# A change to a kernel

A Trainium2 kernel in raw Bass. Each change is traced through the code before it is run; then its result is given, and at the end why.

## The inputs

From the reference program:

~~~python
D_MODEL = 1024
BATCH = 1
SEQ = 1024
DEPTH = 2
CHUNK = 64
D_MIX = D_MODEL
M_HEADS = 4
M_HEAD_DIM = 128
M_WIDTH = M_HEADS * M_HEAD_DIM
CONV_K = 4
A_HEADS = 8
A_KV_HEADS = 2
A_HEAD_DIM = 64
A_WIDTH = A_HEADS * A_HEAD_DIM
A_KV_WIDTH = A_KV_HEADS * A_HEAD_DIM
WINDOW = 128
WIN_CHUNKS = WINDOW // CHUNK
ROPE_THETA = 10000.0
D_FF = 4 * D_MODEL
EPS = 1e-6
SPLIT_SIZES = (M_WIDTH, M_WIDTH, M_WIDTH, M_HEADS, M_HEADS, M_WIDTH, A_WIDTH, A_KV_WIDTH, A_KV_WIDTH)
P_IN = sum(SPLIT_SIZES)
kernel_name = 'hymba_mlstm_swa_block'
_drawn_inputs = setup_inputs
def setup_inputs(seed: int = 0) -> dict:
    key = jax.random.key(seed)
    ks = jax.random.split(key, 16)
    f32 = jnp.float32
    x = jax.random.normal(ks[0], (BATCH, SEQ, D_MODEL), f32)
    norm1_g = 1.0 + 0.02 * jax.random.normal(ks[1], (DEPTH, D_MODEL), f32)
    w_in = jax.random.normal(ks[2], (DEPTH, D_MODEL, P_IN), f32) * D_MODEL ** -0.5
    conv_w = jax.random.normal(ks[3], (DEPTH, CONV_K, 2 * M_WIDTH), f32) * CONV_K ** -0.5
    conv_b = 0.02 * jax.random.normal(ks[4], (DEPTH, 2 * M_WIDTH), f32)
    i_bias = 0.1 * jax.random.normal(ks[5], (DEPTH, M_HEADS), f32)
    f_bias = jnp.broadcast_to(jnp.linspace(3.0, 6.0, M_HEADS, dtype=f32), (DEPTH, M_HEADS)) + 0.1 * jax.random.normal(ks[6], (DEPTH, M_HEADS), f32)
    gate_b = jnp.concatenate([i_bias, f_bias], axis=-1)
    mlstm_norm_g = 1.0 + 0.02 * jax.random.normal(ks[7], (DEPTH, M_WIDTH), f32)
    q_norm_g = 1.0 + 0.02 * jax.random.normal(ks[8], (DEPTH, A_HEAD_DIM), f32)
    k_norm_g = 1.0 + 0.02 * jax.random.normal(ks[9], (DEPTH, A_HEAD_DIM), f32)
    sinks = 0.5 * jax.random.normal(ks[10], (DEPTH, A_HEADS), f32)
    w_out = jax.random.normal(ks[11], (DEPTH, D_MIX, D_MODEL), f32) * D_MIX ** -0.5
    norm2_g = 1.0 + 0.02 * jax.random.normal(ks[12], (DEPTH, D_MODEL), f32)
    w_ff1 = jax.random.normal(ks[13], (DEPTH, D_MODEL, D_FF), f32) * D_MODEL ** -0.5
    w_ff2 = jax.random.normal(ks[14], (DEPTH, D_FF, D_MODEL), f32) * D_FF ** -0.5
    return {'x': x, 'norm1_g': norm1_g, 'w_in': w_in, 'conv_w': conv_w, 'conv_b': conv_b,
            'gate_b': gate_b, 'mlstm_norm_g': mlstm_norm_g, 'q_norm_g': q_norm_g, 'k_norm_g': k_norm_g,
            'sinks': sinks, 'w_out': w_out, 'norm2_g': norm2_g, 'w_ff1': w_ff1, 'w_ff2': w_ff2}
def setup_inputs(seed=0):
    import zlib
    import numpy as np
    out = dict(_drawn_inputs(seed))
    spreads = {}
    factors = {'norm1_g': 3.334,
     'conv_b': 6.906,
     'mlstm_norm_g': 5.852,
     'q_norm_g': 8.0,
     'k_norm_g': 8.0,
     'sinks': 8.0}
    for name, (base, spread) in spreads.items():
        noise = np.random.default_rng([zlib.crc32(name.encode()), seed]).standard_normal(out[name].shape)
        drawn = base * np.exp(spread * noise) if base else spread * noise
        out[name] = __import__('jax').numpy.asarray(drawn.astype(out[name].dtype))
    for name, factor in factors.items():
        out[name] = (out[name] * factor).astype(out[name].dtype)
    return out
~~~

## The kernel

This version passes the check below. Parts that the changes do not touch are left out, as marked.

~~~python
import math
from contextlib import ExitStack
import concourse.bass as bass
from concourse import mybir
F32 = mybir.dt.float32
F32R = mybir.dt.float32r
BF16 = mybir.dt.bfloat16
ALU = mybir.AluOpType
ACT = mybir.ActivationFunctionType
AX = mybir.AxisListType
P = 128
D = 1024
S = 1024
DEPTH = 2
NT = S // P
KT = D // P
MH = 4
AH, KVH, DH = 8, 2, 64
TAPS = 4
# ... lines 20 to 22 left out
UA, UB, UC, UF = 10, 12, 8, 4 * CH
U = UA + UB + UC
# ... lines 25 to 31 left out
RING = 4
def trunk_kernel(nc, x, wtoken, wstream, rows, norm_g, cols, rope, consts, selector, out):
    LN_KAPPA = math.log(4.0 * math.sqrt(P))
    es = ExitStack()
    with es:
# ... lines 37 to 64 left out
        qkT = qk_r("qkT", [P, NT, 2 * MH, P], F32)
        ring_r = Region(qk_r.at)
        raw = [ring_r(f"raw{s}", [P, 4 * GW], F32) for s in range(RING)]
# ... lines 68 to 73 left out
        whi = [br(f"whi{s}", [P, D], F32R) for s in range(RING)]
        br = Region(ahi1_at)
        wlo = [br(f"wlo{s}", [P, D], F32R) for s in range(RING)]
# ... lines 77 to 87 left out
        mgB, erB = [t[:, 0] for t in rwB], [t[:, 1] for t in rwB]
# ... lines 89 to 141 left out
        scl = tc("scl", [P, MH], F32)
# ... lines 143 to 154 left out
        qe = tr_("qe", [P, MH, P], F32)
# ... lines 156 to 213 left out
        s_raw = [sem(f"s_raw{s}") for s in range(RING)]
        w_hi, w_lo, w_more = sem("w_hi"), sem("w_lo"), sem("w_more")
        s_half, s_mult = sem("s_half"), sem("s_mult")
        n_ss, n_v, n_rs, n_y, n_tr, n_hi, n_lo = [sem(f"n_{n}") for n in ("ss", "v", "rs", "y", "tr", "hi", "lo")]
        s_spill = sem("s_spill")
        a_gN, a_ln, a_logf = [sem(f"a_{n}") for n in ("gN", "ln", "logf")]
        a_b, a_bN, a_aN, a_row, a_rz, a_max = [sem(f"a_{n}") for n in ("b", "bN", "aN", "row", "rz", "max")]
# ... lines 221 to 239 left out
        c_rin = [sem(f"c_rin{b}") for b in range(2)]
        c_st, c_kt, c_ks, c_p, c_wd, c_kw, c_scl = [sem(f"c_{n}") for n in ("st", "kt", "ks", "p", "wd", "kw", "scl")]
        c_num, c_kv, c_up, c_den, c_sq, c_rs, c_hn = [
# ... lines 243 to 269 left out
        ROW = (4, 5, 6, 7, 0, 1, 2, 3)
# ... lines 271 to 281 left out
        def out_raw(k):
            return rx[k - 4][:] if k in (4, 5) else raw[(1 + k if k < 4 else k - 5) % RING][:, 0:D]
        def out_split(eng, l, k):
            if k in (4, 6):
                eng.wait_ge(w_lo, l * U + (UA + UB + RING + {4: 1, 6: 2}[k]))
# ... lines 287 to 292 left out
        def _(sp):
            sp.dma_start(ident[:], consts[0]).then_inc(s_const, 16)
            def unit_a(l, n, slot):
                sp.wait_ge(w_lo, l * U + max(n + 1, RING))
                sp.dma_start(raw[slot][:], wtoken[l, n]).then_inc(s_raw[slot], 16)
            def unit(l, n, slot):
                sp.wait_ge(w_lo, l * U + (n + 1))
                k = n - (UA + UB)
                at = n - UA if k < 0 else UB + ROW[k]
                sp.dma_start(raw[slot][:, 0:D], wstream[l, at]).then_inc(s_raw[slot], 16)
            for l in range(DEPTH):
# ... lines 304 to 316 left out
                for n in range(RING, UA):
                    unit_a(l, n, n % RING)
# ... lines 319 to 325 left out
                for p in range(3):
                    unit(l, UA + p, (2 + p) % RING)
# ... lines 328 to 352 left out
                def unit_c(k):
                    out_split(sp, l, k - 6)
                    sp.dma_start(out_raw(k), wstream[l, UB + ROW[k]]).then_inc(s_raw[k - 5], 16)
                def load_b(j, last):
                    if not last:
# ... lines 358 to 364 left out
                        for k in range(3):
                            s = (2 + k) % RING
                            sp.wait_ge(w_lo, l * U + (j * 3 + k) + (UA + RING + 1))
# ... lines 368 to 372 left out
                    else:
                        for k in range(RING):
                            unit(l, UA + UB + k, (1 + k) % RING)
                    if last:
# ... lines 377 to 384 left out
                        for k in (4, 5):
                            sp.dma_start(rx[k - 4][:], wstream[l, UB + ROW[k]]).then_inc(s_par, 16)
# ... lines 387 to 399 left out
                def load_rows(i, p):
                    sp.dma_start(rwB[p][:], rowD[i].partition_broadcast(P)).then_inc(c_rin[p], 16)
# ... lines 402 to 436 left out
                sp.wait_ge(w_lo, l * U + (UA + UB + RING + 2))
# ... lines 438 to 519 left out
                def stream_2(g, residual):
                    if residual:
# ... lines 522 to 538 left out
                if l + 1 < DEPTH:
                    sp.wait_ge(n_y, (l * 2 + 2) * NT)
# ... lines 541 to 576 left out
        per_layer = [slotA[s] + slotB[s] + slotC[s] for s in range(RING)]
# ... lines 578 to 581 left out
        def unit_raw(n, more=False):
            _, _, c, w = MORE[n // 2] if more else BLOCK[n // 2]
            return raw[n % RING][:].rearrange("p (k c) -> p k c", c=GW)[:, :, c:c + w]
# ... lines 585 to 591 left out
        def _(act):
            def split_a(l, n):
                for m in ahead(n):
                    landed(act, l, m % RING, m // RING, 0)
                    nc.scalar.copy(unit_in(m, ahi, True), unit_raw(m, True))
                landed(act, l, n % RING, n // RING, 0)
# ... lines 598 to 623 left out
            for l in range(DEPTH):
# ... lines 625 to 663 left out
                nc.scalar.activation(gex[:], gab[:], ACT.Exp, scale=-1.0).then_inc(a_ln, 1)
                act.wait_ge(a_ln, l * 3 + 2)
                nc.scalar.activation(gln[:], gex[:], ACT.Ln, bias=1.0).then_inc(a_ln, 1)
                act.wait_ge(n_y, (l * 2 + 1) * NT)
# ... lines 668 to 683 left out
                def step_b(j, last):
# ... lines 685 to 691 left out
                    def ev_conv(x):
# ... lines 693 to 700 left out
                        nc.scalar.activation(acc[x % 2][:], ps[:, G + x % 2, :], ACT.Identity, bias=pcol[:, bass.ds(ct + 32, 1)],
                                             scale=pcol[:, bass.ds(ct * TAPS + 3, 1)]).then_inc(b_ev, 1)
                    def tanh_conv(x):
                        act.wait_ge(b_cv, V + (x + 1 + 1))
                        act.wait_ge(b_si, (l * 24 + j * 6) + (x + 1 - 2 + 2))
                        nc.scalar.activation(th[x % 2][:], acc[x % 2][:], ACT.Tanh, scale=0.5).then_inc(b_th, 1)
                    def tanh_gate(x):
                        act.wait_ge(b_g, H + (x + 1))
                        act.wait_ge(b_si, (l * 24 + j * 6) + (x + 1 - 2 + 2))
                        nc.scalar.activation(th[x % 2][:], ps[:, G + x % 2, :], ACT.Tanh, scale=0.5).then_inc(b_ev, 1)
# ... lines 711 to 730 left out
                    def split(k, jj):
                        s = (2 + k) % RING
# ... lines 733 to 774 left out
                def split_out(k):
                    if k in (4, 5):
                        act.wait_ge(s_par, l * 80 + 80)
                    else:
                        s = (1 + k if k < 4 else k - 5) % RING
                        landed(act, l, s, slotA[s] + slotB[s], k // 6)
                    nc.scalar.copy(woh[ROW[k]], out_raw(k)).then_inc(w_hi, 1)
# ... lines 782 to 973 left out
        def _(pool):
            pool.sem_inc(w_lo, RING)
            nc.gpsimd.memset(half[:], -0.5).then_inc(s_half, 1)
            pool.wait_ge(s_half, 1)
            def lo(l, n, slot, hi_ap, lo_ap):
                pool.wait_ge(w_hi, l * U + n + 1)
                nc.gpsimd.tensor_tensor(lo_ap, raw[slot][:, 0:D], hi_ap.bitcast(F32), ALU.subtract).then_inc(w_lo, 1)
            def scale(nb, t):
                pool.wait_ge(n_ss, nb * NT + (t + 2))
                alone(pool)
                nc.gpsimd.tensor_scalar(ssA[:, t:t + 1], ssA[:, t:t + 1], 1.0 / D, EPS, ALU.mult, ALU.add).then_inc(n_v, 1)
                pool.wait_ge(n_v, nb * NT + (t + 1))
                nc.gpsimd.tensor_tensor(rsA[:, t:t + 1], ssA[:, t:t + 1], half[:, 0:1], ALU.pow).then_inc(n_rs, 1)
# ... lines 987 to 991 left out
            def scales_and_units(nb, unit, more):
                scale(nb, 0); scale(nb, 1)
                more(0)
                for t in (2, 3, 4):
                    scale(nb, t)
                pool.wait_ge(w_lo, RING + 2)
                unit(2)
                scale(nb, 5)
                unit(3)
                for t in (6, 7):
                    scale(nb, t)
            for l in range(DEPTH):
                def tables(a, T, n):
                    pool.wait_ge(b_zq[a], n * 32 + 32)
                    pool.wait_ge(b_rc, T + 1)
                    for m in range(2):
                        g = rowp[:, m * DH:(m + 1) * DH].rearrange("p (a d) -> p a d", a=2)
                        cosb = ropeT[a][:, 0:32].unsqueeze(1).to_broadcast([P, 2, 32])
                        nc.gpsimd.tensor_tensor(gcs[a][:, m, 0, :].rearrange("p (a d) -> p a d", a=2), g, cosb, ALU.mult)
                        nc.gpsimd.tensor_tensor(gcs[a][:, m, 1, 0:32], rowp[:, m * DH + 32:m * DH + 64], ropeT[a][:, 64:96], ALU.mult)
                        e = nc.gpsimd.tensor_tensor(gcs[a][:, m, 1, 32:64], rowp[:, m * DH:m * DH + 32], ropeT[a][:, 32:64], ALU.mult)
                    e.then_inc(b_gt, 1)
                def swapped(a, T):
                    pool.wait_ge(b_gt, T + 1)
                    pool.wait_ge(b_add, T + 1)
                    for m, c0, nh in ((0, 0, AH), (1, 512, KVH)):
                        z3 = zq[a][:, c0:c0 + nh * DH].rearrange("p (h d) -> p h d", d=DH)
                        o3 = rsn[:, c0:c0 + nh * DH].rearrange("p (h d) -> p h d", d=DH)
                        for d0, d1 in ((0, 32), (32, 0)):
                            e = nc.gpsimd.tensor_tensor(
                                o3[:, :, d0:d0 + 32], z3[:, :, d1:d1 + 32],
                                gcs[a][:, m, 1, d0:d0 + 32].unsqueeze(1).to_broadcast([P, nh, 32]), ALU.mult)
                    e.then_inc(b_rsn, 1)
                def roots(a, T):
                    pool.wait_ge(b_ss, T + 1)
                    alone(pool)
                    nc.gpsimd.tensor_scalar(ssb[a][:], ssb[a][:], 1.0 / DH, EPS, ALU.mult, ALU.add).then_inc(b_rs, 1)
                    pool.wait_ge(b_rs, T * 2 + 1)
                    nc.gpsimd.tensor_tensor(rsb[a][:], ssb[a][:], half[:, 0:1].to_broadcast([P, 10]), ALU.pow).then_inc(b_rs, 1)
                def unit_a(n):
                    pool.wait_ge(w_hi, l * U + (n + 1))
                    for m in ahead(n):
                        nc.gpsimd.tensor_tensor(unit_in(m, alo, True), unit_raw(m, True), unit_in(m, ahi, True).bitcast(F32), ALU.subtract)
                    nc.gpsimd.tensor_tensor(unit_in(n, alo), unit_raw(n), unit_in(n, ahi).bitcast(F32), ALU.subtract).then_inc(w_lo, 1)
# ... lines 1036 to 1046 stand in the diff
                tables(0, l * NT, l * 4); tables(1, l * NT + 1, l * 4)
                swapped(0, l * NT)
                roots(0, l * NT); roots(1, l * NT + 1)
                lo(l, UA, 2, whi[2][:, 0:D], wlo[2][:, 0:D])
                lo(l, UA + 1, 3, whi[3][:, 0:D], wlo[3][:, 0:D])
                swapped(1, l * NT + 1)
                def step_b(j, last):
                    pool.wait_ge(b_rq, l * NT + j * 2 + 3)
                    lo(l, j * 3 + (UA + 2), 0, whi[0][:, 0:D], wlo[0][:, 0:D])
                    if not last:
                        T, n = l * NT + (j * 2 + 2), l * 4 + j + 1
                        tables(0, T, n); tables(1, T + 1, n)
                        lo(l, j * 3 + (UA + 3), 2, whi[2][:, 0:D], wlo[2][:, 0:D])
                        swapped(0, T)
                        roots(0, T); roots(1, T + 1)
                        lo(l, j * 3 + (UA + 4), 3, whi[3][:, 0:D], wlo[3][:, 0:D])
                        swapped(1, T + 1)
                step_b(0, False)
                with pool.Fori(1, MH - 1) as j:
                    step_b(j, False)
                step_b(MH - 1, True)
                def masked(j, p):
                    pool.wait_ge(c_rin[p], (l * 4 + j) * 16 + 16)
                    nc.gpsimd.tensor_tensor(mgB[p], mgB[p], maskf[:].unsqueeze(1).to_broadcast([P, MH, P]), ALU.add).then_inc(c_msk, 1)
                def att_lo(j, p):
                    T = l * NT + (j * 2 + p)
                    pool.wait_ge(c_ah, T + 1)
                    nc.gpsimd.tensor_tensor(mxl[p][:, 0:4, :], att[p][:], mxh[p][:, 0:4, :].bitcast(F32), ALU.subtract).then_inc(c_al, 1)
                pool.wait_ge(s_mask, 32)
                masked(0, 0); masked(0, 1)
                att_lo(0, 0)
                def lo_out(k):
                    pool.wait_ge(w_hi, l * U + (UA + UB + k + 1))
                    nc.gpsimd.tensor_tensor(wol[ROW[k]], out_raw(k), woh[ROW[k]].bitcast(F32), ALU.subtract).then_inc(w_lo, 1)
                def scale_c(j, p):
                    T = l * NT + (j * 2 + p)
                    pool.wait_ge(c_den, T * 7 + 6)
                    alone(pool)
                    nc.gpsimd.tensor_scalar(vv[:], vv[:], 1.0 / P, EPS, ALU.mult, ALU.add).then_inc(c_rs, 1)
                    pool.wait_ge(c_rs, T * 2 + 1)
                    nc.gpsimd.tensor_tensor(rsc[:], vv[:], half[:, 0:MH], ALU.pow).then_inc(c_rs, 1)
                def mix_lo(j, p):
                    pool.wait_ge(c_mh, l * NT + (j * 2 + p) + 1)
                    nc.gpsimd.tensor_tensor(mxl[p][:, 4:8, :], mixf[:], mxh[p][:, 4:8, :].bitcast(F32), ALU.subtract).then_inc(c_ml, 1)
                scale_c(0, 0)
                pool.wait_ge(c_hn, l * NT + 1)
# ... lines 1093 to 1101 stand in the diff
                    chunk(j, 0, j); chunk(j, 1, j + 1)
                J = NT // 2 - 1
                chunk(J, 0, J)
                nb = l * 2 + 1
                E = NT - 2
                pool.wait_ge(n_ss, nb * NT + (E + 1))
                alone(pool)
                nc.gpsimd.tensor_scalar(ssA[:, 0:E], ssA[:, 0:E], 1.0 / D, EPS, ALU.mult, ALU.add).then_inc(n_v, E)
                pool.wait_ge(n_v, nb * NT + E)
                nc.gpsimd.tensor_tensor(rsA[:, 0:E], ssA[:, 0:E], half[:, 0:E], ALU.pow).then_inc(n_rs, E)
                scale_c(J, 1); mix_lo(J, 1)
                scale(nb, E)
                def plain_lo(i, q):
                    pool.wait_ge(m1_hi, l * FM + (4 * i + q + 1))
                    s = SLOT[PLAIN[i][q]]
                    nc.gpsimd.tensor_tensor(w1s[:, s, 1, :], w1_plain(i, q), w1s[:, s, 0, :].bitcast(F32), ALU.subtract).then_inc(m1_lo, 1)
                plain_lo(0, 0); plain_lo(0, 1)
                for _ in range(6):
                    pool.sem_inc(w_lo, 1)
# ... lines 1121 to 1130 left out
                scale(nb, NT - 1)
                for q in range(4):
                    plain_lo(1, q)
                for pos in range(7):
                    w1_lo(1, 0, pos)
                for pos in range(7):
                    w1_lo(1, 1, pos)
                with pool.Fori(2, LAST + 1) as j:
                    for c in range(2):
                        for pos in range(7):
                            w1_lo(j, c, pos)
                with pool.Fori(0, GR) as g:
                    for r in ORD2:
                        w2_lo(g, r)
                if l + 1 < DEPTH:
                    def unit_next(n):
                        pool.wait_ge(w_hi, (l + 1) * U + (n + 1))
                        for m in ahead(n):
                            nc.gpsimd.tensor_tensor(unit_in(m, alo, True), unit_raw(m, True), unit_in(m, ahi, True).bitcast(F32), ALU.subtract)
# ... lines 1150 to 1155 stand in the diff
        def _(pe):
            pe.sem_inc(n_tr, 2)
            for s_ in (b_sc, b_pt, b_pv):
                pe.sem_inc(s_, 1)
            pe.sem_inc(c_op, 4)
            def norm_t(nb, t):
                bank = norm_bank(nb, t)
                pe.wait_ge(n_y, nb * NT + (t + 1))
                if nb % 2 == 1 and t == 2:
                    pe.wait_ge(c_up, nb // 2 * NT + NT)
                elif nb % 2 == 0 and nb > 0 and t == 1:
                    pe.wait_ge(n_lo, nb * NT + 3)
                else:
                    pe.wait_ge(n_lo, nb * NT + (t + 1))
                for k in range(KT):
                    mm = pe.transpose(ps[:, bank + k // 4, (k % 4) * P:(k % 4) * P + P], ybuf[t % 2][:, k * P:(k + 1) * P], ident[:])
                mm.then_inc(n_tr, 1)
            def three(out_ap, pairs):
                n = 3 * len(pairs)
                c = 0
                for lh, ll, rh, rl in pairs:
                    for a, b in ((lh, rh), (lh, rl), (ll, rh)):
                        mm = pe.matmul(out_ap, a, b, start=(c == 0), stop=(c == n - 1))
                        c += 1
                return mm
            pe.wait_ge(s_const, 16)
            for l in range(DEPTH):
                def tile(g, n):
                    pe.wait_ge(a_ev, l * (3 * NT) + g * NT + (n + 1))
# ... lines 1185 to 1193 stand in the diff
                        for i, (a, b) in enumerate(((h_, wh), (h_, wl), (l_, wh))):
                            mm = pe.matmul(ps[:, G + n % 2, 0:GC[g]], a, b[:, k, :], start=(k == 0 and i == 0), stop=(k == KT - 1 and i == 2))
                    mm.then_inc(a_done, 1)
                if l == 0:
                    norm_t(l * 2, 0)
                    norm_t(l * 2, 1)
                for t in range(NT):
                    if l > 0 and t + 2 < NT:
                        if t < 2:
                            pe.wait_ge(y_acc, l * YM - 3 * (1 - t))
                        norm_t(l * 2, t + 2)
                    pe.wait_ge(n_lo, l * (2 * NT) + (max(t, 1 if l > 0 else 0) + 1 + 2))
                    tile(0, t)
                    if l == 0 and t + 2 < NT:
                        norm_t(l * 2, t + 2)
                def rows_b():
                    pe.wait_ge(s_mask, 32)
                    pe.wait_ge(a_logf, l + 1)
                    pe.matmul(ps[:, OB + 1, 0:NT * MH], tri[:], logf[:], start=True, stop=True).then_inc(a_b, 1)
# ... lines 1213 to 1233 left out
                def step_b(j, first, last):
                    T = [l * NT + j * 2, l * NT + (j * 2 + 1)]
                    H = l * 24 + j * 6
                    def big(x):
                        k3 = x // 2
                        s = (2 + k3) % RING
                        if x % 2 == 0:
                            pe.wait_ge(w_lo, l * U + j * 3 + (UA + k3 + 1 + RING))
# ... lines 1242 to 1316 left out
                def scores_c(j, p, i, T):
                    pe.wait_ge(c_ks, T + 1)
                    for h in range(MH):
                        mm = pe.matmul(ps[:, TB, h * P:(h + 1) * P], kTs[:, h, :], qkT[:, i, h, :], start=True, stop=True)
# ... lines 1321 to 1329 left out
                def row(p, n, k):
                    w, m = slice(n * 512, (n + 1) * 512), (k + 4) % KT
                    for a, b in ((mxh, woh), (mxh, wol), (mxl, woh)):
                        mm = pe.matmul(ps[:, G + n, :], a[p][:, m, :], b[k][:, w],
                                       start=(k == 4 and a is mxh and b is woh), stop=(k == 3 and a is mxl), skip_group_check=True)
                    return mm
                def project(T, p, n, att_part, mix_part):
                    if att_part:
                        pe.wait_ge(c_al, T + 1)
                        pe.wait_ge(c_x, T * 2 + (n + 1))
                        for k in range(4, KT):
                            mm = row(p, n, k)
                    if mix_part:
                        pe.wait_ge(c_mh, T + 1)
                        pe.wait_ge(c_ml, T + 1)
                        for k in range(4):
                            mm = row(p, n, k)
                        mm.then_inc(c_op, 1)
                    return mm
                def step_c(j, p, first):
                    i = j * 2 + p
                    T = l * NT + i
                    second = isinstance(j, int) and i == 1
                    if not first:
                        if not second:
# ... lines 1355 to 1361 left out
                    if not first:
                        pe.wait_ge(c_up, T)
                        pe.wait_ge(c_hn, T)
                    for h in range(MH):
                        o = (h % 2) * (P + 2)
                        if not first:
                            pe.matmul(ps[:, OB + h // 2, o:o + P + 1], qe[:, h, :], Cst[:, h, 0:P + 1], start=True, stop=False)
                        mm = pe.matmul(ps[:, OB + h // 2, o:o + P + 1], wd[:, h, :], vaug[p][:, h, 0:P + 1], start=first, stop=True)
                    mm.then_inc(c_num, 1)
                    if not first and not second:
                        project(T - 1, 1 - p, 0, False, True)
                    pe.wait_ge(c_kw, T + 1)
                    pe.wait_ge(c_p, T + 1)
                    pe.wait_ge(c_scl, T + 1)
                    for h in range(MH):
                        o = (h % 2) * (P + 2)
                        mm = pe.matmul(ps[:, SB + h // 2, o:o + P + 1], kwn[:, h, :], vaug[p][:, h, 0:P + 1], start=True, stop=True)
                    mm.then_inc(c_kv, 1)
                    if first:
                        scores_c(0, 1, 1, T + 1)
                        pe.wait_ge(b_ev, (l + 1) * 24 + 2)
                        pe.wait_ge(c_al, T + 1)
# ... lines 1384 to 1390 stand in the diff
                        pe.wait_ge(c_ml, T)
                        for k in range(4, 8):
                            out_split(pe, l, k)
                            for n in range(2):
                                mm = row(1 - p, n, ROW[k])
                                if k == 7:
                                    mm.then_inc(c_op, 1)
                    else:
                        project(T - 1, 1 - p, 1, True, True)
                    pe.wait_ge(c_hn, T + 1)
                    pe.wait_ge(c_wd, T + 1)
# ... lines 1402 to 1407 stand in the diff
                    step_c(j, 0, False)
                    step_c(j, 1, False)
                project(l * NT + (NT - 1), 1, 0, True, True)
                norm_t(l * 2 + 1, 0)
                project(l * NT + (NT - 1), 1, 1, True, False).then_inc(c_ap, 1)
                norm_t(l * 2 + 1, 1)
                project(l * NT + (NT - 1), 1, 1, False, True)
                norm_t(l * 2 + 1, 2)
                nb = l * 2 + 1
                def plain(out_ap, i, a, th, c0, n):
                    pairs = []
                    for k in range(KT):
                        s, c = SLOT[PLAIN[i][2 * a + k // 4]], (k % 4) * P
                        pairs.append((w1s[:, s, 0, c:c + P], w1s[:, s, 1, c:c + P], hT[:, th, 0, k, c0:c0 + n], hT[:, th, 1, k, c0:c0 + n]))
                    return three(out_ap, pairs)
                for q in range(4):
                    pe.wait_ge(n_lo, nb * NT + (2 * q + 2 + 2))
                    for a in range(2):
                        if q == 0:
# ... lines 1427 to 1516 left out
        def _(dve):
# ... lines 1518 to 1531 left out
            def scale(nb, n):
                dve.wait_ge(n_rs, nb * NT + (n + 1))
                dve.wait_ge(n_tr, nb * NT + (n + 1))
                if n == 0:
                    dve.wait_ge(s_gain, nb * 16 + 16)
                V.scalar_tensor_tensor(ybuf[n % 2][:], xs[:, tile_of(nb, n), :], rsA[:, n:n + 1], gB[:], ALU.mult, ALU.mult).then_inc(n_y, 1)
# ... lines 1538 to 1543 left out
            for l in range(DEPTH):
# ... lines 1545 to 1547 left out
                def rotate(a, T, first):
# ... lines 1549 to 1551 left out
                    for m, c0, nh in ((0, 0, AH), (1, 512, KVH)):
                        e = V.tensor_tensor(rc[:, c0:c0 + nh * DH].rearrange("p (h d) -> p h d", d=DH),
                                            zq[a][:, c0:c0 + nh * DH].rearrange("p (h d) -> p h d", d=DH),
                                            gcs[a][:, m, 0, :].unsqueeze(1).to_broadcast([P, nh, DH]), ALU.mult)
                    e.then_inc(b_rc, 1)
                    dve.wait_ge(b_rc, T + 3)
                    dve.wait_ge(b_rsn, T + 1)
                    V.tensor_tensor(rc[:], rc[:], rsn[:], ALU.add).then_inc(b_add, 1)
                    dve.wait_ge(b_add, T + 2)
                    dve.wait_ge(b_rs, T * 2 + 2)
                    if not first:
                        dve.wait_ge(b_qkt, T)
                    V.tensor_tensor(rq[:, 0:4].rearrange("p m g d -> p g m d"),
                                    rc[:, 0:512].rearrange("p (g m d) -> p g m d", g=2, d=DH),
                                    rsb[a][:, 0:AH].rearrange("p (g m) -> p g m", g=2).unsqueeze(3).to_broadcast([P, 2, 4, DH]), ALU.mult)
                    V.tensor_tensor(rq[:, 4], rc[:, 512:640].rearrange("p (g d) -> p g d", d=DH),
                                    rsb[a][:, AH:AH + 2].unsqueeze(2).to_broadcast([P, 2, DH]), ALU.mult).then_inc(b_rq, 1)
                def gates(t):
                    dve.wait_ge(a_ev, l * (3 * NT) + (t + 1 + 2))
                    V.tensor_tensor(gN[:, tile_of(l * 2, t), :], zst[t % 4][:, ZG:ZG + 8], rowp[:, 136:144], ALU.add).then_inc(a_gN, 1)
                if l == 0:
                    scale(l * 2, 0)
                    scale(l * 2, 1)
# ... lines 1575 to 1587 stand in the diff
                        V.tensor_scalar(rowp[:, 0:DH], rowp[:, 0:DH], DH ** -0.5, None, ALU.mult).then_inc(s_mult, 1)
                        V.tensor_scalar(nsink[:], rowp[:, 128:136], -1.0, None, ALU.mult)
                    if t >= (2 if l == 0 else 4):
                        gates(t - 2 if l == 0 else t - 4)
                for t in range(NT - 2 if l == 0 else NT - 4, NT):
                    gates(t)
                dve.wait_ge(a_gN, (l + 1) * NT)
                dve.wait_ge(a_ln, l * 3 + 3)
                V.scalar_tensor_tensor(logf[:].rearrange("p (t h) -> p t h", h=MH), gN[:, :, 4:8], 0.0,
                                       gln[:].rearrange("p (t h) -> p t h", h=MH), ALU.min, ALU.subtract).then_inc(a_logf, 1)
                V.memset(eRow[:], 0.0).then_inc(a_rz, 1)
                V.memset(Minit[:], 0.0).then_inc(a_rz, 1)
                dve.wait_ge(a_b, l + 1)
                V.tensor_copy(bN[:], ps[:, OB + 1, 0:NT * MH]).then_inc(a_bN, 1)
                dve.wait_ge(a_bN, l + 1)
                V.tensor_tensor(aN[:].rearrange("p (t h) -> p t h", h=MH), gN[:, :, 0:4],
                                bN[:].rearrange("p (t h) -> p t h", h=MH), ALU.subtract).then_inc(a_aN, 1)
                dve.wait_ge(a_row, l + 1)
                dve.wait_ge(a_rz, (l + 1) * 2)
                V.tensor_copy(eRow[:].rearrange("h (t c) -> h t c", c=P)[:, 1:NT, 0:1],
# ... lines 1608 to 1611 left out
                V.tensor_tensor(Minit[:, 1:NT].unsqueeze(2), Mneg[:].rearrange("h (t c) -> h t c", c=P)[:, 0:NT - 1, P - 1:P],
                                eRow[:].rearrange("h (t c) -> h t c", c=P)[:, 1:NT, 0:1], ALU.add).then_inc(a_max, 1)
                dve.wait_ge(a_max, l * 4 + 3)
                V.tensor_tensor(eRow[:].rearrange("h (t c) -> h t c", c=P), Minit[:].unsqueeze(2).to_broadcast([MH, NT, P]),
                                Mneg[:].rearrange("h (t c) -> h t c", c=P), ALU.subtract).then_inc(a_max, 1)
                dve.wait_ge(a_max, l * 4 + 4)
                V.tensor_scalar(Mneg[:], Mneg[:], -1.0, None, ALU.mult).then_inc(a_neg, 1)
# ... lines 1619 to 1630 left out
                def weights(i, T, last):
                    dve.wait_ge(c_st, T + 1)
                    dve.wait_ge(c_p, T + 1)
                    V.tensor_tensor(wd[:], ps[:, TB, :].rearrange("p (h c) -> p h c", c=P), pc[:], ALU.mult).then_inc(c_wd, 1)
                    dve.wait_ge(c_kt, T + 1)
                    V.tensor_tensor(kwn[:], ps[:, TB + 1, :].rearrange("p (h c) -> p h c", c=P), pc[:, :, P - 1:P].to_broadcast([P, MH, P]), ALU.mult).then_inc(c_kw, 1)
                    if not last:
                        V.tensor_copy(kTs[:], qkT[:, i + 1, MH:2 * MH, :]).then_inc(c_ks, 1)
                def lo_out(k):
                    dve.wait_ge(w_hi, l * U + (UA + UB + k + 1))
                    V.tensor_tensor(wol[ROW[k]], out_raw(k), woh[ROW[k]].bitcast(F32), ALU.subtract).then_inc(c_wl, 1)
                def first_chunk():
                    dve.wait_ge(c_rin[0], l * 64 + 16)
                    V.tensor_copy(scl[:].unsqueeze(2), erB[0][:, :, P - 1:P]).then_inc(c_scl, 1)
                    weights(0, l * NT, False)
                def step_b(j, first, last):
# ... lines 1647 to 1673 left out
                    def context(a):
# ... lines 1675 to 1677 left out
                        V.tensor_tensor(den[:].rearrange("p (b h) -> p b h", b=2).unsqueeze(3), o4[:, :, :, DH:DH + 1],
                                        esk[a][:].rearrange("p (b h) -> p b h", b=2).unsqueeze(3), ALU.add).then_inc(b_den, 1)
# ... lines 1680 to 1684 left out
                        V.tensor_tensor(ctxb[:].rearrange("p (b h d) -> p b h d", b=2, d=DH), o4[:, :, :, 0:DH],
                                        rden[:].rearrange("p (b h) -> p b h", b=2).unsqueeze(3).to_broadcast([P, 2, 4, DH]), ALU.mult).then_inc(b_ctx, 1)
                    def conv(x):
# ... lines 1688 to 1692 left out
                        V.scalar_tensor_tensor(a_, st[:, 2 + o:2 + o + 512], w[2], a_, ALU.mult, ALU.add).then_inc(b_tap, 1)
                        dve.wait_ge(b_tap, W * 2 + (x * 2 + 1))
                        V.scalar_tensor_tensor(a_, st[:, 1 + o:1 + o + 512], w[1], a_, ALU.mult, ALU.add).then_inc(b_tap, 1)
                        dve.wait_ge(b_tap, W * 2 + (x * 2 + 2))
                        V.scalar_tensor_tensor(a_, st[:, o:o + 512], w[0], a_, ALU.mult, ALU.add).then_inc(b_cv, 1)
                    def silu(x):
# ... lines 1699 to 1701 left out
                        V.scalar_tensor_tensor(qkT[:, o:o + 4, hd, :], th[x % 2][:].rearrange("p (t c) -> p t c", c=P), 1.0,
                                               acc[x % 2][:].rearrange("p (t c) -> p t c", c=P), ALU.add, ALU.mult).then_inc(b_si, 1)
                    def gate(x):
                        dve.wait_ge(b_ev, H + (x + 1 + 2))
                        dve.wait_ge(b_si, H + (x + 1))
                        V.tensor_scalar(acc[x % 2][:], th[x % 2][:], 1.0, pcol[:, bass.ds(j + 40, 1)], ALU.add, ALU.mult).then_inc(b_gs, 1)
# ... lines 1708 to 1718 left out
                    silu(2); conv(3)
                    if not last:
                        ssq(1, T[1] + 2)
                        rotate(0, T[0] + 2, False)
                    silu(3)
                    if last:
                        V.tensor_copy(kTs[:], qkT[:, 0, MH:2 * MH, :]).then_inc(c_ks, 1)
                        V.memset(vaug[0][:, :, P:P + 1], 1.0).then_inc(c_one, 1)
                        V.memset(Cst[:], 0.0).then_inc(c_one, 1)
                    gate(4)
                    if last:
                        first_chunk()
                        lo_out(0); lo_out(1)
                    gate(5)
                step_b(0, True, False)
                with dve.Fori(1, MH - 1) as j:
                    step_b(j, False, False)
                step_b(MH - 1, False, True)
                for b in range(2):
# ... lines 1738 to 1753 stand in the diff
                    if not (first or second):
                        residual(l, j, p, 0, 1)
                    dve.wait_ge(c_num, T + 1)
                    dd = ps[:, OB:OB + 2, 0:2 * (P + 2)].rearrange("p b (h c) -> p b h c", c=P + 2)
                    V.tensor_copy(dn[:].rearrange("p (b h) -> p b h", b=2).unsqueeze(3), dd[:, :, :, P:P + 1]).then_inc(c_den, 1)
                    dve.wait_ge(c_den, T * 7 + 1)
                    V.scalar_tensor_tensor(dm[:], dn[:], -1.0, dn[:], ALU.mult, ALU.max).then_inc(c_den, 1)
                    dve.wait_ge(c_den, T * 7 + 2)
                    V.tensor_tensor(dx[:], dm[:], emN[:, bass.ds(i * MH, MH)], ALU.max).then_inc(c_den, 1)
                    dve.wait_ge(c_den, T * 7 + 3)
                    V.reciprocal(rr[:], dx[:]).then_inc(c_den, 1)
                    dve.wait_ge(c_den, T * 7 + 4)
                    V.tensor_tensor(r2[:], rr[:], rr[:], ALU.mult).then_inc(c_den, 1)
                    if first:
                        lo_out(2)
                    elif second:
                        lo_out(7)
                    dve.wait_ge(c_den, T * 7 + 5)
                    dve.wait_ge(c_sq, T + 1)
                    V.tensor_tensor(vv[:], r2[:], ssc[:], ALU.mult).then_inc(c_den, 1)
                    dve.wait_ge(c_kv, T + 1)
                    for h in range(MH):
                        o = (h % 2) * (P + 2)
                        e = V.scalar_tensor_tensor(Cst[:, h, 0:P + 1], Cst[:, h, 0:P + 1], scl[:, h:h + 1],
                                                   ps[:, SB + h // 2, o:o + P + 1], ALU.mult, ALU.add)
                    e.then_inc(c_up, 1)
                    if first:
                        lo_out(3)
                    dve.wait_ge(c_rs, T * 2 + 2)
                    V.scalar_tensor_tensor(fsc[:], rr[:], 0.5, rsc[:], ALU.mult, ALU.mult).then_inc(c_den, 1)
                    dve.wait_ge(c_den, T * 7 + 7)
                    if not first:
# ... lines 1786 to 1798 stand in the diff
                        dve.wait_ge(c_ml, (l + 1) * NT)
                        scale(l * 2 + 1, 0)
                        scale(l * 2 + 1, 1)
                def residual(l, j, p, n, back):
                    i1 = (j * 2 + p) - back
                    dve.wait_ge(c_op, l * (2 * NT) + (i1 * 2 + (n + 5)))
                    q = (p + back) % 2
                    if q == 0:
                        dve.wait_ge(c_xt[0], (l * 4 + j) * 32 + (32 if p == 1 else 0))
                    else:
                        dve.wait_ge(c_xt[1], (l * 4 + j) * 32)
                    c = slice(n * 512, (n + 1) * 512)
                    V.tensor_tensor(xs[:, i1, c], ps[:, G + n, :], xt[q][:, c], ALU.add).then_inc(c_x, 1)
                step_c(0, 0, True, False)
                step_c(0, 1, False, False)
                step_c(1, 0, False, False)
                step_c(1, 1, False, False)
                with dve.Fori(2, NT // 2 - 1) as j:
                    step_c(j, 0, False, False)
                    step_c(j, 1, False, False)
                step_c(NT // 2 - 1, 0, False, False)
                step_c(NT // 2 - 1, 1, False, True)
                residual(l, NT // 2, 0, 0, 1)
                nb = l * 2 + 1
                scale(nb, 2)
                norm_lo(nb, 0)
                norm_lo(nb, 1)
                residual(l, NT // 2, 0, 1, 1)
                scale(nb, 3)
                for t in range(2, NT):
                    if t == 4:
                        dve.wait_ge(s_spill, l * (32 * NT) + 32 * NT)
                    if t >= 4:
# ... lines 1832 to 1834 left out
                        if t + 2 < NT:
                            scale(nb, t + 2)
                        dve.wait_ge(t_sum, l * 11 + (2 * t - 7))
                        V.tensor_tensor(tf[2][:, 1, :, c:c + P], ps[:, bank + 1, :].rearrange("p (k c) -> p k c", c=P), tf[1][:, 1, :, c:c + P], ALU.subtract).then_inc(t_sum, 1)
                    else:
                        norm_lo(nb, t)
                        scale(nb, t + 2)
# ... lines 1842 to 1995 left out
                def half_0(g, residual):
                    for n, r in enumerate(ORD2):
                        add(g, 0, r, False)
                        if residual and n == 3:
                            residual_2(g, 0)
                def half_1(g, residual, more):
                    for n, r in enumerate(ORD2):
                        add(g, 1, r, False)
                        if residual and n == 3:
# ... lines 2005 to 2012 left out
                for n, r in enumerate(ORD2):
                    add(7, 1, r, False)
                    if l + 1 < DEPTH:
                        nb = l * 2 + 2
                        if n in (1, 2):
                            scale(nb, n - 1)
                        if n == 3:
                            norm_lo(nb, 0)
                            scale(nb, 2)
                        if n == 5:
                            norm_lo(nb, 1)
                            scale(nb, 3)
# ... lines 2025 to 2070 left out
~~~

## The check

Each version is built for the chip and then run in the instruction-level simulator with its race detector on. The run must end, and the outputs must be finite and agree with the reference within bounds. A version can fail by a data race, a semaphore race, a deadlock, NaN or inf, wrong values, a read of memory that it has not written, or a refusal by the build. The simulator fills memory that was never written with NaN and refuses most reads of bytes that still belong to an earlier tile.

## Change 1, to the kernel above

~~~diff
--- before.py
+++ after.py
@@ -1036,11 +1036,11 @@
                 if l == 0:
                     scales_and_units(l * 2, unit_a, more_lo)
                 else:
-                    scale(l * 2, 4)
+                    scale(l * 2, 4); scale(l * 2, 5)
                     unit_a(2)
-                    scale(l * 2, 5)
+                    scale(l * 2, 6)
                     unit_a(3)
-                    scale(l * 2, 6); scale(l * 2, 7)
+                    scale(l * 2, 7)
                 for n in range(RING, UA):
                     unit_a(n)
                 pool.wait_ge(s_mult, l + 1)
@@ -1093,9 +1093,11 @@
                 lo_out(4)
                 lo_out(6)
                 mix_lo(0, 0)
+                scale_c(0, 1)
+                pool.wait_ge(c_hn, l * NT + 2)
+                att_lo(0, 1)
                 masked(1, 0)
-                scale_c(0, 1)
-                att_lo(0, 1); mix_lo(0, 1); att_lo(1, 0)
+                mix_lo(0, 1); att_lo(1, 0)
                 def chunk(j, p, jn):
                     masked(jn, 1 - p); scale_c(j, p); att_lo(jn, 1 - p); mix_lo(j, p)
                 with pool.Fori(1, NT // 2 - 1) as j:
@@ -1150,6 +1152,7 @@
                         nc.gpsimd.tensor_tensor(unit_in(n, alo), unit_raw(n), unit_in(n, ahi).bitcast(F32), ALU.subtract).then_inc(w_lo, 1)
                     for n in range(4):
                         scale(l * 2 + 2, n)
+                    pool.wait_ge(n_y, (l * 2 + 2) * NT + 2)
                     unit_next(0); unit_next(1)
                     more_lo(l + 1)
         @block.tensor
@@ -1185,9 +1188,11 @@
                     t = tile_of(l * 2, n) if g == 0 else n
                     wh, wl = ((ahi0, alo0), (ahi1, alo1), (ahi2, alo2))[g]
                     for k in range(KT):
-                        if n == 0 and k == 0:
+                        if n == 0 and k == (4 if g == 0 else 0):
                             pe.wait_ge(w_lo, l * U + (4 * g + 2 + RING))
-                            if g == 0:
+                        if n == 0 and k == 0 and g == 0:
+                            pe.wait_ge(w_lo, l * U + (1 + RING))
+                            if g == 0 and k == 0:
                                 pe.wait_ge(w_more, 2 * l + 2)
                         c = (t % 4) * P
                         h_, l_ = hT[:, t // 4, 0, k, c:c + P], hT[:, t // 4, 1, k, c:c + P]
@@ -1384,7 +1389,7 @@
                         pe.wait_ge(c_x, T * 2 + 2)
                         for k in range(4):
                             out_split(pe, l, k)
-                            for n in range(2):
+                            for n in range(2 if k < 3 else 1):
                                 row(p, n, ROW[k])
                     elif second:
                         pe.wait_ge(c_mh, T)
@@ -1402,6 +1407,8 @@
                     for h in range(MH):
                         mm = pe.transpose(ps[:, TB + 1, h * P:(h + 1) * P], hn[:, h, :], ident[:])
                     mm.then_inc(c_ht, 1)
+                    if first:
+                        row(p, 1, ROW[3])
                 step_c(0, 0, True); step_c(0, 1, False)
                 step_c(1, 0, False); step_c(1, 1, False)
                 with pe.Fori(2, NT // 2) as j:
@@ -1575,13 +1582,15 @@
                     dve.wait_ge(w_hi, 1)
                     V.tensor_tensor(unit_in(0, alo), unit_raw(0), unit_in(0, ahi).bitcast(F32), ALU.subtract).then_inc(w_lo, 1)
                 for t in range(NT):
+                    if l > 0 and 2 <= t < NT - 2:
+                        scale(l * 2, t + 2)
                     if l == 0 or t >= 2:
                         norm_lo(l * 2, t)
                         if l == 0 and t == 0:
                             dve.wait_ge(w_hi, 2)
                             dve.wait_ge(w_lo, RING + 1)
                             V.tensor_tensor(unit_in(1, alo), unit_raw(1), unit_in(1, ahi).bitcast(F32), ALU.subtract).then_inc(w_lo, 1)
-                        if t + 2 < NT:
+                        if l == 0 and t + 2 < NT:
                             scale(l * 2, t + 2)
                     if t == (1 if l == 0 else 3):
                         dve.wait_ge(s_par, l * 80 + 48)
@@ -1738,16 +1747,21 @@
                     dve.wait_ge(b_ao[b], (l + 1) * 64 + 1)
                 V.memset(vaug[1][:, :, P:P + 1], 1.0).then_inc(c_one, 1)
                 dve.wait_ge(c_one, l * 3 + 3)
+                def scaled(j, p):
+                    i = j * 2 + p
+                    T = l * NT + i
+                    dve.wait_ge(c_rin[p], (l * 4 + j) * 16 + 16)
+                    dve.wait_ge(c_up, T)
+                    dve.wait_ge(c_num, T)
+                    V.tensor_copy(scl[:].unsqueeze(2), erB[p][:, :, P - 1:P]).then_inc(c_scl, 1)
+                    V.tensor_tensor(qe[:], erB[p], qkT[:, i, 0:MH, :], ALU.mult)
                 def step_c(j, p, first, last):
                     i = j * 2 + p
                     T = l * NT + i
                     second = isinstance(j, int) and i == 1
+                    if not (first or second):
+                        scaled(j, p)
                     if not first:
-                        dve.wait_ge(c_rin[p], (l * 4 + j) * 16 + 16)
-                        dve.wait_ge(c_up, T)
-                        dve.wait_ge(c_num, T)
-                        V.tensor_copy(scl[:].unsqueeze(2), erB[p][:, :, P - 1:P]).then_inc(c_scl, 1)
-                        V.tensor_tensor(qe[:], erB[p], qkT[:, i, 0:MH, :], ALU.mult)
                         weights(i, T, last)
                     if second:
                         lo_out(5)
@@ -1786,13 +1800,15 @@
                         dve.wait_ge(c_ht, T)
                     V.tensor_tensor(hn[:].rearrange("p (b h) c -> p b h c", b=2), dd[:, :, :, 0:P],
                                     fsc[:].rearrange("p (b h) -> p b h", b=2).unsqueeze(3).to_broadcast([P, 2, 2, P]), ALU.mult).then_inc(c_hn, 1)
+                    if first:
+                        scaled(0, 1)
+                    if second:
+                        residual(l, j, p, 0, 1)
                     dve.wait_ge(c_ht, T + 1)
                     dve.wait_ge(c_xt[p], (l * 4 + j) * 32 + 32)
                     if not first:
                         dve.wait_ge(c_ml, T)
                     V.tensor_tensor(mixf[:], ps[:, TB + 1, :].rearrange("p (h c) -> p h c", c=P), gst[p][:], ALU.mult).then_inc(c_mix, 1)
-                    if second:
-                        residual(l, j, p, 0, 1)
                     if not first:
                         residual(l, j, p, 1, 1)
                     if last:
~~~

### Trace

1. Hunks in order.
 - Pool, layer 1: `scale(l * 2, 5..7)` moved around `unit_a(2)` and `unit_a(3)` (n_ss, n_v, n_rs, w_hi, w_lo).
 - Pool, chunk 1: `scale_c(0, 1)`, a new wait on c_hn and `att_lo(0, 1)` now precede `masked(1, 0)` (c_den, c_rs, c_hn, c_al, c_msk; mgB[0], mxl[1]).
 - Pool, layer end: new wait n_y >= (l*2+2)*NT+2 before `unit_next(0)`.
 - PE `tile`: for g = 0 the w_lo wait is split between k = 0 and k = 4.
 - PE first chunk: `row(p, 1, ROW[3])` (bank G+1) moves behind the transposes and c_ht.
 - DVE, layer 1: `scale(l * 2, t + 2)` moves before `norm_lo(l * 2, t)` (ybuf, n_y).
 - DVE: `scaled` is split from `step_c`; chunk 1's scl and qe are written after chunk 0's hn.
 - DVE: chunk 1's `residual(…, 0, 1)` moves before the c_ht wait.

2. Pool scales in layer 1. The order becomes 4, 5, unit 2, 6, unit 3, 7; each scale still increments n_v and n_rs once, in tile order, so the values 20 to 23 keep their meaning. Can `scale(2, 5)` wait for something that unit 2's low half releases? Unit 2's w_lo frees raw slot 2 for unit 6 (`max(n + 1, RING)` = 7, plus U). A cycle would need ACT's square of tile 5 to follow its split of unit 6. In the old order all squares up to tile 7 came before unit 4's low half. ACT's order there is left out; the printed lines show no cycle.

3. DVE scale before norm_lo in layer 1. Does ybuf get overwritten before its transpose? t = 2: scale 4 writes ybuf[0] and waits n_tr >= 16+5 = 21; with `pe.sem_inc(n_tr, 2)` that is transposes through tile 2. PE `norm_t(2, 2)` needs n_y >= 19 and n_lo >= 19, which `scale(2, 2)` and earlier layers already give. t = 3: n_tr >= 22 needs `norm_t(3)`, issued at PE t = 1 after tile(0,0), whose n_lo wait is 16+1+3 = 20: tiles 0 and 1, already lowered. t = 5: scale 7 needs tile 5's transpose, with n_lo >= 22: norm_lo through tile 3, done before. No transpose that these scales wait for needs the norm_lo that now comes later. The set of scales is 4..7 (`2 <= t < NT - 2`), and the guard `if l == 0 and t + 2 < NT` removes the second copy. Closed on both data and deadlock.

4. PE `tile`. g = 0, n = 0, k = 0 waits w_lo >= l*30+5: unit 0; k = 4 waits l*30+6: unit 1. Which k does unit 0 cover? `raw` is [P, 4*GW], seen as `"p (k c)"` and chosen by `BLOCK[n // 2]`, so each unit carries four k values of a block. Which half comes first rests on `unit_in`, left out; the plain reading is unit 0 for k 0..3 and unit 1 for k 4..7. Can value 5 be met by other increments? In layer 0 four come from `pool.sem_inc(w_lo, RING)` and one from DVE's unit 0; unit 1 waits `RING + 1` and pool's unit 2 waits `RING + 2`, so the fifth is unit 0. In layer 1 the base is 30+4: A 10, B 12, C 2 from `lo_out(4)`, `lo_out(6)` plus 6 sem_incs. `unit_next(0)` makes 35. The w_more wait stays at k = 0. Groups 1 and 2 keep 10 and 14 at k = 0.

5. Does an ahead-of-time part of unit 1 matter for k < 4? DVE lowers units 0 and 1 in layer 0 with no loop over `ahead`, so nothing there hangs on them; w_more covers the MORE parts.

6. The new n_y wait. For l = 0 it is n_y >= 18. DVE raises it in the last add loop: `scale(nb, 0)` at n = 1 and `scale(nb, 1)` at n = 2. Those wait n_rs 17 and 18, which pool gives before its wait, and n_tr 17 and 18, met by 16 transposes plus the initial 2. Gain data comes from SP's queue. Does an add with n <= 2 need unit_next? Those adds consume second feed-forward products, whose low halves pool finished in its `w2_lo` loop. PE's need for w_lo >= 35 lies after that stream. No cycle.

7. Deferred row. `row(p, 1, 7)` has neither start (k == 4) nor stop (k == 3 with mxl), so it is a middle of bank G+1's accumulation. Between, PE transposes into TB+1, another bank, so by the Trainium skill's PSUM page the has_written bits of G+1 are untouched. Chunk 1's rows k 0..3 follow in PE program order, and matmuls complete in that order. `out_split(pe, l, 3)` ran before n = 0. Could a c_ht waiter overwrite mxh[0]? The next attention half for that buffer is chunk 2, which must in any case await chunk 0's rows. Bank G+1 is read only after c_op, raised at k == 7 in chunk 1.

8. `scaled(0, 1)`. Waits: c_rin[1] >= l*64+16, already needed by `masked(0, 1)`; c_up >= l*8+1, raised earlier in this chunk; c_num >= l*8+1, already waited. Is scl still in use? Its reader is the Cst update, covered by c_up. PE's chunk 0 wait c_scl >= l*8+1 keeps its meaning; chunk 1's needs l*8+2, raised here. qe has no reader in chunk 0 (`if not first`), and its last reader in the previous layer is covered by c_num. It is still issued before chunk 1's `weights`, whose c_wd follows on DVE's FIFO. The region behind `tr_` is left out, so an alias still read before c_ht cannot be tested.

9. The residual hoist. i1 = 0, n = 0: c_op >= l*16+5, with 4 initial: PE's k == 7, n == 0 row of chunk 1. Before that PE waits c_mh and c_ml (pool's `mix_lo(0, 0)`, before `scale_c(0, 1)`) and out_split values from DVE `lo_out(5)` and `lo_out(7)`, both earlier on DVE. PE waits c_hn T+1 only after those rows, and DVE has already issued hn. No cycle. c_xt[0] >= l*128+32 was met in chunk 0. c_x keeps its order: n = 0, then n = 1.

10. Pool chunk 1. c_hn >= l*8+2 needs DVE hn of chunk 1: c_rs from `scale_c(0, 1)`, placed before; c_ht of chunk 0, independent of pool; c_p of chunk 1, using `masked(0, 1)`, done; c_sq of chunk 1, from ACT. Does ACT compute chunk 2's exponent, needing `masked(1, 0)`, before chunk 1's square? ACT's lines are left out. Then the pool wait would close a cycle. In print, c_p of chunk 2 is wanted only by `weights` in chunk 2. c_al of chunk 1 is first needed by the projection in chunk 2; chunk 1 on PE uses T-1 only. Chunk 1's mix_lo stays after att_lo, and the later order of c_msk, c_al and c_ml is unchanged.

11. Weighing: the waits in print are all satisfiable and the moved writes are covered. The riskiest new access is qe and scl written before c_ht, closed by `dve.wait_ge(c_up, T)` and `dve.wait_ge(c_num, T)`. The residual risk is a hang through c_msk on ACT's unseen order. The forecast is a pass.

Verdict before the run: it passes the check (chance of passing: 79 in 100).

### Result

The version passed the check. It also gave the right result on a Trainium2 chip.

## Why change 1 passed

A near version failed with a data race:

~~~text
RaceCondition: Single-core race (core 0)
READ(alo1_98) without proper synchronization with prior op WRITE(alo1_98) which is Pool instruction #28, but this READ is only synchronized with Pool instructions through #27.
Prior Instruction I-5139 :  PL TensorTensor wait:S[w_hi]>=6 out=[dt.float32r@alo1_98_set+510:[[4096, 128], [512, 4], [1, 2]]] in=[dt.float32@raw2_62_set:[[1032, 128], [258, 4], [1, 2]], dt.float32@ahi1_66_set+510:[[4096, 128], [512, 4], [1, 2]]] op=AluOpType.subtract 
[cut]
~~~

From that version to this one:

~~~diff
--- before.py
+++ after.py
@@ -1037,9 +1037,9 @@
                     scales_and_units(l * 2, unit_a, more_lo)
                 else:
-                    scale(l * 2, 4)
+                    scale(l * 2, 4); scale(l * 2, 5)
                     unit_a(2)
-                    scale(l * 2, 5)
+                    scale(l * 2, 6)
                     unit_a(3)
-                    scale(l * 2, 6); scale(l * 2, 7)
+                    scale(l * 2, 7)
                 for n in range(RING, UA):
                     unit_a(n)
@@ -1153,4 +1153,5 @@
                     for n in range(4):
                         scale(l * 2 + 2, n)
+                    pool.wait_ge(n_y, (l * 2 + 2) * NT + 2)
                     unit_next(0); unit_next(1)
                     more_lo(l + 1)
@@ -1188,6 +1189,8 @@
                     wh, wl = ((ahi0, alo0), (ahi1, alo1), (ahi2, alo2))[g]
                     for k in range(KT):
-                        if n == 0 and k in (0, 4):
-                            pe.wait_ge(w_lo, l * U + (4 * g + k // 4 + 1 + RING))
+                        if n == 0 and k == (4 if g == 0 else 0):
+                            pe.wait_ge(w_lo, l * U + (4 * g + 2 + RING))
+                        if n == 0 and k == 0 and g == 0:
+                            pe.wait_ge(w_lo, l * U + (1 + RING))
                             if g == 0 and k == 0:
                                 pe.wait_ge(w_more, 2 * l + 2)
@@ -1580,4 +1583,6 @@
                     V.tensor_tensor(unit_in(0, alo), unit_raw(0), unit_in(0, ahi).bitcast(F32), ALU.subtract).then_inc(w_lo, 1)
                 for t in range(NT):
+                    if l > 0 and 2 <= t < NT - 2:
+                        scale(l * 2, t + 2)
                     if l == 0 or t >= 2:
                         norm_lo(l * 2, t)
@@ -1586,5 +1591,5 @@
                             dve.wait_ge(w_lo, RING + 1)
                             V.tensor_tensor(unit_in(1, alo), unit_raw(1), unit_in(1, ahi).bitcast(F32), ALU.subtract).then_inc(w_lo, 1)
-                        if t + 2 < NT:
+                        if l == 0 and t + 2 < NT:
                             scale(l * 2, t + 2)
                     if t == (1 if l == 0 else 3):
~~~

The easiest place to break was PE's first wait for group 1's weight low halves. In the near version every group split its wait: for g = 1, k = 0, `4 * g + k // 4 + 1 + RING` gave 9, which with four initial increments covers units 0 to 4.

The message names Pool's write of `alo1` after `S[w_hi]>=6`, so inside `unit_a(5)`. It reads `raw2` and writes two columns at offset 510 for four k values. By `raw[n % RING]` this is likely m = 6 of `for m in ahead(n)`, a piece belonging to k 0 to 3. It carries no increment of its own; unit 5's final subtraction raises w_lo to 10. A PE read released at 9 therefore has no order with it, and the message says synchronization reached only #27, not #28.

The passing version splits only g = 0. Its condition `k == (4 if g == 0 else 0)` makes group 1 wait at k = 0 for `4 * g + 2 + RING`, that is 10, so the ahead piece is covered. Group 0 may start at 5 because it also waits `w_more`, `2 * l + 2`.

The rule comes from the code and the message: a semaphore value covers only work before its increment, and half a group's k values need more than the unit named for them.

The trace in hindsight. The forecast was right, but the trace closed the real risk only in part. Step 4 recorded that groups 1 and 2 keep 10 and 14 at k = 0, without saying what that protects.

Step 5's clause "w_more covers the MORE parts" is false as a general statement. That wait stands only under g = 0; the near run shows an `alo1` piece written in `unit_a(5)` that needs w_lo at 10. Step 2's "20 to 23" is false: n_v and n_rs reach 21 to 24. Step 10's "independent of pool" is false: chunk 0's hn waits `c_rs` from `scale_c(0, 0)`, which stands earlier on Pool, so no cycle follows. Step 10's "wanted only by `weights` in chunk 2" is false too: PE's `step_c` also has `pe.wait_ge(c_p, T + 1)`, though for chunk 2 that wait likewise stands in chunk 2.

Step 4's k split, step 8's alias doubt and step 10's ACT order rested on left-out lines. The pass settles the last as no hang, and shows no reported race on the first two.

To carry over. When one wait on a group of weight units is split by k, list every write into each half, including pieces written ahead with no increment of their own, and check which later increment covers them.
